# A change to a kernel

A Trainium2 kernel in Tile for eight cores. Each change is traced through the code before it is run; then its result is given, and at the end why.

## The inputs

From the reference program:

~~~python
D_MODEL = 1024
BATCH = 1
SEQ = 512
DEPTH = 1
N_HEADS = 8
HEAD_DIM = 64
ATTN_WIDTH = N_HEADS * HEAD_DIM
IDX_HEADS = 4
IDX_DIM = 64
TOPK_MAX = 256
Q_BLOCK = 128
POOL_WINDOWS = (2, 4, 8, 16)
POOL_GROUPS = 4
POOL_GROUP_DIM = 128
POOL_WIDTH = POOL_GROUPS * POOL_GROUP_DIM
D_FF = 2816
CONV_WIDTH = 3
EPS = 1e-6
N_MOD = 6
IN_SIZES = (ATTN_WIDTH, ATTN_WIDTH, ATTN_WIDTH,
            IDX_HEADS * IDX_DIM, IDX_DIM, IDX_HEADS,
            POOL_WIDTH,
            D_MODEL, D_MODEL)
IN_TOTAL = sum(IN_SIZES)
kernel_name = "hybrid_dsa_pool_convffn_block"
_drawn_inputs = setup_float32
def setup_float32(seed: int = 0) -> dict:
    key = jax.random.key(0)
    ks = jax.random.split(key, 20)
    f = jnp.float32
    D = D_MODEL
    nrm = lambda k, shape, fan: jax.random.normal(k, shape, f) * (fan ** -0.5)
    return {
        "x": jax.random.normal(ks[0], (BATCH, SEQ, D), f),
        "c": jax.random.normal(ks[1], (BATCH, D), f),
        "w_ada": nrm(ks[2], (DEPTH, D, N_MOD * D), D) * 0.5,
        "b_ada": jax.random.normal(ks[3], (DEPTH, N_MOD * D), f) * 0.02,
        "norm1_g": 1.0 + 0.05 * jax.random.normal(ks[4], (DEPTH, D), f),
        "w_in": nrm(ks[5], (DEPTH, D, IN_TOTAL), D),
        "q_norm_g": 1.0 + 0.05 * jax.random.normal(ks[6], (DEPTH, HEAD_DIM), f),
        "k_norm_g": 1.0 + 0.05 * jax.random.normal(ks[7], (DEPTH, HEAD_DIM), f),
        "w_attn_br": nrm(ks[8], (DEPTH, ATTN_WIDTH, D), ATTN_WIDTH),
        "w_pool_grp": nrm(ks[9], (DEPTH, POOL_GROUPS, POOL_GROUP_DIM, POOL_GROUP_DIM), POOL_GROUP_DIM),
        "pool_scale": 1.0 + 0.1 * jax.random.normal(ks[10], (DEPTH, POOL_WIDTH), f),
        "w_pool_br": nrm(ks[11], (DEPTH, POOL_WIDTH, D), POOL_WIDTH),
        "w_out": nrm(ks[12], (DEPTH, D, D), D),
        "norm2_g": 1.0 + 0.05 * jax.random.normal(ks[13], (DEPTH, D), f),
        "w_up": nrm(ks[14], (DEPTH, D, 2 * D_FF), D),
        "conv_w": nrm(ks[15], (DEPTH, CONV_WIDTH, 2 * D_FF), CONV_WIDTH),
        "conv_b": jax.random.normal(ks[16], (DEPTH, 2 * D_FF), f) * 0.02,
        "w_down": nrm(ks[17], (DEPTH, D_FF, D), D_FF),
    }
def setup_float32(seed=0):
    import zlib
    import numpy as np
    out = dict(_drawn_inputs(seed))
    spreads = {}
    factors = {'norm1_g': 3.005,
     'q_norm_g': 8.0,
     'k_norm_g': 8.0,
     'pool_scale': 3.569,
     'norm2_g': 3.736,
     'conv_b': 8.0}
    for name, (base, spread) in spreads.items():
        noise = np.random.default_rng([zlib.crc32(name.encode()), seed]).standard_normal(out[name].shape)
        drawn = base * np.exp(spread * noise) if base else spread * noise
        out[name] = __import__('jax').numpy.asarray(drawn.astype(out[name].dtype))
    for name, factor in factors.items():
        out[name] = (out[name] * factor).astype(out[name].dtype)
    return out
def setup_inputs():
    return {k: jnp.asarray(v).astype(jnp.bfloat16) for k, v in setup_float32(0).items()}
~~~

## The kernel

This version passes the check below. Parts that the changes do not touch are left out, as marked.

~~~python
import ml_dtypes
import numpy as np
import concourse.bass as bass
import concourse.tile as tile
from concourse import mybir
BF = mybir.dt.bfloat16
F32 = mybir.dt.float32
I16 = mybir.dt.int16
I32 = mybir.dt.int32
A = mybir.AluOpType
AF = mybir.ActivationFunctionType
X = mybir.AxisListType.X
# ... lines 13 to 28 left out
def _constants():
    eye = np.eye(128, dtype=np.float32)
    p = np.arange(128)
    ident = np.concatenate([eye, eye[:, :64] + eye[:, 64:]], 1)
# ... lines 33 to 63 left out
    causal = np.zeros((8, 64, 1024), np.float32)
# ... lines 65 to 78 left out
def kernel(tc: tile.TileContext, ins: dict, outs: list) -> None:
    nc = tc.nc
    V, S, T, P = nc.vector, nc.scalar, nc.tensor, nc.gpsimd
    out = outs[0]
    base_d, band_d, causal_d, aug_d, i2f_d, search_d, sel_d = [
        nc.inline_tensor(a, name=n) for a, n in zip(_constants(), ("cbase", "cband", "ccausal", "caug", "ci2f", "csearch", "csel"))
    ]
    with tc.sbuf_pool(name="sb", bufs=1) as sb, tc.psum_pool(name="ps", bufs=1) as pp, tc.manual_schedule():
        def sbt(shape, dt, name, tag=None):
            return sb.tile(shape, dt, name=name, tag=tag or name)
        def bank(i, name, shape=(128, 512), dt=F32):
            return pp.tile(list(shape), dt, name=name, tag=f"bank{i}")
        def load(dst, src):
            nc.sync.dma_start(out=dst, in_=src)
# ... lines 93 to 98 left out
        load(ct[:], ins["c"].rearrange("o p -> p o"))
        wa = sbt([128, 6144], BF, "wa")
        wad = ins["w_ada"][0]
        load(wa[:, 0:2048], wad[:, 0:2048])
        xo = sbt([64, 1024], BF, "xo")
        S.dma_start(out=xo[:], in_=ins["x"][0])
        cb = sbt([128, 256], BF, "cb")
        load(cb[:], base_d[:, :])
        ident, i2, negi = cb[:, 0:128], cb[:, 128:192], cb[:, 192:256]
# ... lines 108 to 110 left out
        S.dma_start(out=veca[0:8, :], in_=rows("norm1_g"))
        S.dma_start(out=veca[8:56, :], in_=rows("b_ada"))
        w_in = ins["w_in"][0].rearrange("(k p) n -> p k n", p=128)
        widx = sbt([128, 8, 324], BF, "widx")
# ... lines 115 to 123 stand in the diff
        kT = sbt([66, 512], BF, "kT")
        band = sbt([128, 272], BF, "band")
        csr = sbt([128, 768], BF, "csr")
        i2b, cntz, takz, later = csr[:, 0:128], csr[0:64, 128:192], csr[0:64, 192:256], csr[:, 256:768]
        csl = sbt([128, 32], F32, "csl")
        wg = sbt([128, 8, 256], BF, "wg")
        vecb = sbt([12, 128], BF, "vecb")
        cvv = sbt([8, 352], BF, "cvv")
# ... lines 132 to 137 left out
        w_down = ins["w_down"][0].rearrange("(r q) n -> q r n", r=8)
        wd = [sbt([128, 8, 1024], BF, f"wd{j}") for j in range(2)]
        def gate(dst):
            P.memset(dst, 0.0)
# ... lines 142 to 147 stand in the diff
            load(gqk[:, 1:2], ins["k_norm_g"].rearrange("o p -> p o"))
            aug = aug_d[bass.ds(pid, 1), :, :].rearrange("o p f -> (o p) f")
            load(qT[64:66, :], aug[:, 0:512])
            load(kT[64:66, :], aug[:, 512:1024])
            load(band[:], band_d[bass.ds(pid, 1), :, :].rearrange("o p f -> (o p) f"))
        def load_branches():
            load(vecb[0:8, :], rows("norm2_g"))
            load(vecb[8:12, :], rows("pool_scale"))
            load(cvv[0:2, :], ins["conv_b"].rearrange("o (h n) -> (o h) n", h=2)[:, bass.ds(pid * 352, 352)])
            cwd = ins["conv_w"][0].rearrange("j (h n) -> j h n", h=2)
            for j in range(3):
                load(cvv[2 + 2 * j : 4 + 2 * j, :], cwd[j, :, bass.ds(pid * 352, 352)])
            for i, off in enumerate((2372, 3396)):
                load(wg[:, :, 128 * i : 128 * i + 128], w_in[:, :, bass.ds(pid * 128 + off, 128)])
            load(wgrp[:], ins["w_pool_grp"][0].rearrange("g c d -> c g d"))
            load(wpb[:], ins["w_pool_br"][0].rearrange("(g d) n -> d g n", d=128))
            load(wa[:, 2048:6144], wad[:, 2048:6144])
            for h in range(2):
                load(wbr[64 * h : 64 * h + 64, :, :], ins["w_attn_br"][0].rearrange("(r d) n -> d r n", d=64))
            for h in range(2):
                load(xh[64 * h : 64 * h + 64, :], ins["x"][0, :, 512 * h : 512 * h + 512])
# ... lines 169 to 171 left out
        def load_down(j, parts):
            n = 128 if j < 2 else 96
            for c in parts:
                load(wd[j][0:n, 2 * c : 2 * c + 2, :], w_down[128 * j : 128 * j + n, 2 * c : 2 * c + 2, :])
        mg1 = sbt([128, 8, 16], F32, "mg1")
        mg2 = sbt([128, 8, 32], F32, "mg2")
# ... lines 178 to 188 left out
        with tc.collective(replica_groups=G, shared_outs=[t[:] for t in shared], sems=17) as cc:
            sems = list(cc.sems)
            warm_count = [0]
            def warm(b, n):
                warm_count[0] += 1
                t = bank(b, f"warm{warm_count[0]}")
                for _ in range(n):
                    T.matmul(t[:], lhsT=zero[:, 0:128], rhs=zero[:], start=True, stop=True)
            def send(dst, src, pattern="R p f -> S p R f"):
                s = sems.pop(0)
                return dst, s, cc.remote_dma_broadcast_einops(dst, src, remote_sem=s, repeat=pattern)
            def send_all(dst, src):
                s = sems.pop(0)
                return dst, s, cc.remote_dma_broadcast_einops(dst, src, remote_sem=s, rearrange="R p S f -> S p R f")
            def recv(handle):
                dst, s, inc = handle
                cc.wait_inc(s, inc, acquire=[dst])
            warm(7, 8)
            sc32 = sbt([128, 1], F32, "sc32")
            S.activation(sc32[:], ct[:], AF.Silu)
            scp = sbt([128, 2], BF, "scp")
            V.tensor_copy(scp[:, 0:1], sc32[:])
            V.tensor_tensor(out=scp[:, 1:2], in0=sc32[:], in1=scp[:, 0:1], op=A.subtract)
            def mod_partials(ps, first, n):
                for t in range(n):
                    for h in range(2):
                        T.matmul(
# ... lines 216 to 225 stand in the diff
            qb = sbt([128, 2, 2, 128], BF, "qb")
            P.memset(qb[:], 0.0)
            junk = sbt([128, 1024], BF, "junk")
            ss = sbt([64, 1], F32, "ss")
# ... lines 230 to 233 left out
            V.tensor_scalar(out=ms[:], in0=ss[:], scalar1=1.0 / 1024, scalar2=EPS, op0=A.mult, op1=A.add)
# ... lines 235 to 238 left out
            for i, step in enumerate(STEPS):
                P.tensor_scalar(out=i2w[:, i, :], in0=i2f[:], scalar1=step, scalar2=0.0, op0=A.mult, op1=A.add)
            dg = sbt([64, 2, 64], BF, "dg")
            V.tensor_scalar(out=dg[:, 0, :], in0=ident[0:64, 0:64], scalar1=rstd[:], scalar2=None, op0=A.mult)
            V.scalar_tensor_tensor(
                out=dg[:, 1, :], in0=ident[0:64, 0:64], scalar=rstd[:], in1=dg[:, 0, :], op0=A.mult, op1=A.subtract
            )
            psv = bank(2, "psv", (128, 56), BF)
# ... lines 247 to 257 stand in the diff
                        stop=h == 1,
                    )
            warm(7, 6)
            mod1 = sbt([128, 16], F32, "mod1")
            V.tensor_reduce(out=mod1[:], in_=mg1[:].rearrange("p r t -> p t r"), op=A.add, axis=X)
            V.tensor_tensor(out=mod1[:], in0=mod1[:], in1=vt[:, 8:24], op=A.add)
            a1 = sbt([128, 8], F32, "a1")
            V.scalar_tensor_tensor(
                out=a1[:], in0=mod1[:, 8:16], scalar=1.0, in1=vt[:, 0:8], op0=A.add, op1=A.mult
            )
# ... lines 268 to 287 stand in the diff
            psk = bank(2, "psk", (128, 64))
            psi = [bank(b, f"psi{m}", (128, 64)) for m, b in enumerate((0, 4))]
            psw = bank(3, "psw", (128, 4))
            def index_keys(which):
                for n in which:
                    src, k = parts[n]
                    for g in range(2):
                        T.matmul(
                            psk[64 * g : 64 * g + 64, :], lhsT=widx[:, k, 256:320], rhs=rows_of(src, k),
                            start=n == 0, stop=n == 15,
                        )
            def index_queries(which):
                for m in range(2):
                    for n in which:
                        src, k = parts[n]
                        T.matmul(
                            psi[m][:], lhsT=widx[:, k, 128 * m : 128 * m + 128], rhs=rows_of(src, k),
                            start=n == 0, stop=n == 15,
                        )
                for n in which:
                    src, k = parts[n]
                    for g in range(2):
                        T.matmul(
# ... lines 311 to 319 stand in the diff
            V.tensor_tensor(out=kp[:, 1, :], in0=psk[:], in1=kp[:, 0, :], op=A.subtract)
            x_ki = send(kiT[:].rearrange("p r h t -> p r (h t)"), kp[:].rearrange("p h t -> p (h t)"))
            x_h = [
                send(hT[:, 4 * i : 4 * i + 4, :, :], hhi[i][:].rearrange("p (k t) -> p k t", k=4), "R p k t -> S p k R t")
                for i in range(2)
            ]
            warm(7, 8)
            for g in range(2):
                rs = slice(64 * g, 64 * g + 64)
                for m in range(2):
                    S.copy(qb[rs, 0, m, rs], psi[m][rs, :])
                    V.tensor_tensor(out=qb[rs, 1, m, rs], in0=psi[m][rs, :], in1=qb[rs, 0, m, rs], op=A.subtract)
            wp = sbt([128, 2], F32, "wp")
# ... lines 333 to 353 stand in the diff
            qk = sbt([128, 4, 128], BF, "qk")
            def project(i, half):
                if i % 2 == 0 and half == 0:
                    psq[i // 2] = bank((0, 1)[i // 2], f"psq{i // 2}")
                p, o = psq[i // 2], 256 * (i % 2)
                for k in range(4 * half, 4 * half + 4):
                    T.matmul(
                        p[:, o : o + 256], lhsT=hT[:, k, 2 * i : 2 * i + 2, :].rearrange("p r t -> p (r t)"),
                        rhs=wq[:, k, :], start=k == 0, stop=k == 7,
                    )
            def squares(i):
                p, o = psq[i // 2], 256 * (i % 2)
                for j in range(2):
                    S.activation(
                        junk[:, 0:64], p[:, o + 64 * j : o + 64 * j + 64], AF.Square, accum_out=ssq[:, i, j : j + 1]
                    )
            def values(j):
                S.copy(
                    vu[:, 2 * j : 2 * j + 2, :], psq[j][:].rearrange("p (i c) -> p i c", i=2)[:, :, 128:256]
                )
            rq = sbt([128, 8], F32, "rq")
            rq2 = sbt([128, 8], F32, "rq2")
            def root():
# ... lines 377 to 383 left out
            def pool():
# ... lines 385 to 395 left out
                S.copy(plo[:], psp[:])
                x_pool.append(send(pooled[:], plo[:]))
            gq32 = sbt([64, 2], F32, "gq32")
            S.activation(gq32[:, 0:1], gqk[:, 0:1], AF.Copy, scale=0.125)
            S.copy(gq32[:, 1:2], gqk[:, 1:2])
            pst = []
            def scale(i):
                for j in range(2):
                    o = 256 * (i % 2) + 64 * j
                    S.activation(
                        qk[:, i, 64 * j : 64 * j + 64], psq[i // 2][:, o : o + 64], AF.Copy,
                        scale=rq2[:, 2 * i + j : 2 * i + j + 1],
                    )
            def turn(i):
                if not pst:
                    pst.append(bank(3, "pst", (64, 2, 512), BF))
                for j in range(2):
# ... lines 413 to 431 stand in the diff
                if half == 0:
                    psg[j] = bank(7, f"psg{j}")
                for k in range(4 * half, 4 * half + 4):
                    T.matmul(
                        psg[j][:], lhsT=wg[:, k, 128 * j : 128 * j + 128], rhs=hT[:, k, :, :],
                        start=k == 0, stop=k == 7,
                    )
                if half:
                    S.activation(tg[:, j, :], psg[j][:], AF.Tanh, scale=0.5)
            wgT = sbt([128, 4, 128], BF, "wgT")
            wps = sbt([128, 4, 128], BF, "wps")
            def groups():
                psgt = bank(5, "psgt", (128, 4, 128), BF)
                for g in range(4):
                    T.transpose(psgt[:, g, :], wgrp[:, g, :], ident)
                S.copy(wgT[:], psgt[:])
                for g in range(4):
                    P.tensor_scalar(
                        out=wps[:, g, :], in0=wpb[:, g, :], scalar1=vt2[:, 8 + g : 9 + g], scalar2=0.0,
                        op0=A.mult, op1=A.add,
                    )
            weff = sbt([64, 8, 128], BF, "weff")
            def pool_weights(b):
                pse = bank(5, f"pse{b}", (64, 4, 128))
                for r in range(4):
                    g, h = (4 * b + r) // 2, r % 2
                    T.matmul(
                        pse[:, r, :], lhsT=wgT[:, g, 64 * h : 64 * h + 64], rhs=wps[:, g, :], start=True, stop=True
                    )
                S.copy(weff[:, 4 * b : 4 * b + 4, :], pse[:])
            psm2 = []
            mp2 = sbt([128, 32], F32, "mp2")
            def rest_of_mod(q):
                if not psm2:
                    psm2.append(bank(4, "psm2", (128, 32)))
# ... lines 467 to 492 stand in the diff
            V.tensor_copy(kb[:], bound[:].bitcast(I16))
            p1 = sbt([128, 1], F32, "p1")
            V.tensor_scalar(out=p1[:], in0=kb[:], scalar1=2.0, scalar2=7.0 - SPAN, op0=A.mult, op1=A.add)
            p2 = sbt([128, 4], F32, "p2")
            V.tensor_scalar(out=p2[:], in0=csl[:, 4:8], scalar1=kb[:], scalar2=None, op0=A.subtract)
            flip = sbt([128, 512], I16, "flip", tag="mg")
            key = sbt([128, 512], I16, "key", tag="h2")
            V.tensor_scalar(
                out=flip[:], in0=sbf[:].bitcast(I16), scalar1=0.0, scalar2=32767.0, op0=A.is_lt, op1=A.mult
# ... lines 502 to 504 left out
            V.tensor_scalar(out=e0[:], in0=sg[:], scalar1=-256.0, scalar2=None, op0=A.is_ge)
            T.matmul(pn[:, 1:2], lhsT=i2b, rhs=e0[:], start=True, stop=True)
# ... lines 507 to 509 left out
            V.tensor_scalar(out=ep[:], in0=pn[:, 1:2], scalar1=1.5, scalar2=p1[:], op0=A.is_ge, op1=A.mult)
            V.tensor_scalar(out=t4[0][:], in0=p2[:], scalar1=ep[:], scalar2=None, op0=A.add)
            nz = sbt([64, 2], F32, "nz")
            rz = sbt([64, 1], F32, "rz")
# ... lines 514 to 516 left out
            work1 = sbt([64, 512], F32, "work1", tag="r1")
            psz, psr = [], []
            def zeros1():
                psz.append(bank(4, "psz", (128, 4, 64), BF))
                for j in range(4):
                    T.transpose(psz[0][:, j, :], z[:, 128 * j : 128 * j + 128], ident[0:64, 0:64])
                S.copy(zT[:], psz[0][:])
            def zeros2():
                psr.append(bank(5, "psr", (64, 512)))
                for j in range(4):
                    T.matmul(
                        psr[0][:, 128 * j : 512], lhsT=zT[:, j, :], rhs=later[:, 0 : 512 - 128 * j],
                        start=j == 0, stop=False,
                    )
                T.matmul(psr[0][:], lhsT=cntz, rhs=z[:], start=False, stop=True)
            def zeros3():
                S.activation(zs[:], psr[0][:], AF.Sign, bias=rz[:], scale=-1.0)
# ... lines 534 to 543 stand in the diff
                ind = sbt([128, 3], BF, f"ind{i}")
                S.activation(ja[:], key[:], AF.Sign, bias=t4[i][:, 2:3], scale=-1.0, accum_out=acc[:, 2:3])
                for c in range(2):
                    V.tensor_scalar(
# ... lines 548 to 567 stand in the diff
                for c in range(3):
# ... lines 569 to 585 stand in the diff
            )
            above = sbt([64, 512], BF, "above", tag="finb")
            ch = sbt([64, 1], F32, "ch")
            V.tensor_scalar(
                out=above[:], in0=key[0:64, :], scalar1=hi[:], scalar2=None, op0=A.is_gt, op1=A.add, accum_out=ch[:]
            )
            work = sbt([64, 512], F32, "work")
            V.scalar_tensor_tensor(
                out=work[:], in0=above[:], scalar=TAKEN, in1=work1[:], op0=A.mult, op1=A.add
            )
            more = sbt([64, 4], F32, "more")
            V.tensor_scalar(
                out=more[:, 0:1], in0=ch[:], scalar1=128.0, scalar2=nz[:, 1:2], op0=A.subtract, op1=A.mult
# ... lines 599 to 601 left out
            V.max(m8[:], work[:])
            V.tensor_scalar(
                out=sent[:], in0=csl[0:64, 24:32], scalar1=more[:, 0:1], scalar2=HUGE, op0=A.is_ge, op1=A.mult
            )
            V.tensor_scalar(out=more[:, 1:2], in0=more[:, 0:1], scalar1=0.0, scalar2=8.0, op0=A.max, op1=A.min)
            V.tensor_tensor(out=more[:, 2:3], in0=more[:, 0:1], in1=more[:, 1:2], op=A.not_equal)
            V.tensor_tensor(out=m8[:], in0=m8[:], in1=sent[:], op=A.add)
            V.match_replace(work[:], m8[:], work[:], TAKEN)
            T.matmul(pn[0:1, 6:7], lhsT=more[:, 2:3], rhs=csl[0:64, 3:4], start=True, stop=True)
# ... lines 611 to 635 stand in the diff
                T.matmul(pssc[i][:, 0:w], lhsT=qT[:, 128 * i : 128 * i + 128], rhs=kT[:, 0:w], start=True, stop=False)
# ... lines 637 to 643 stand in the diff
                for h in range(2):
                    T.matmul(
                        pssc[i][64 * h : 64 * h + 64, 0:w], lhsT=negi[0:64, :], rhs=mk[:, 2 * i + h, 0:w],
                        start=False, stop=True,
                    )
            recv(x_pool[0])
            psyp = bank(2, "psyp")
            def pool_branch(half):
                for r in range(4 * half, 4 * half + 4):
                    T.matmul(psyp[:], lhsT=weff[:, r, :], rhs=pooled[:, r, :], start=r == 0, stop=r == 7)
# ... lines 654 to 660 left out
            pso = bank(4, "pso", (128, 256))
# ... lines 662 to 687 left out
            def send_o(h):
                rs = slice(64 * h, 64 * h + 64)
                V.tensor_copy(ob[rs, :], pso[rs, :])
                return send(oall[rs], ob[rs, :])
# ... lines 692 to 696 left out
            S.copy(pT[:, 3, :, :], pspt[3][:])
# ... lines 698 to 703 left out
            S.copy(pT[:, 1, 0:2, :], pspt[1][:, 0:2, :])
            x_o = [send_o(1)]
            flip_p(0)
            V.tensor_copy(pT[:, 0, 0, :], pspt[0][:, 0, :])
            attend(1)
# ... lines 709 to 714 stand in the diff
            recv(x_mg2)
            mod2 = sbt([128, 32], F32, "mod2")
            V.tensor_reduce(out=mod2[:], in_=mg2[:].rearrange("p r t -> p t r"), op=A.add, axis=X)
            V.tensor_tensor(out=mod2[:], in0=mod2[:], in1=vt[:, 24:56], op=A.add)
            b2 = mod2[:, 8:16]
            a2 = sbt([128, 8], F32, "a2")
            V.scalar_tensor_tensor(
                out=a2[:], in0=mod2[:, 16:24], scalar=1.0, in1=vt2[:, 0:8], op0=A.add, op1=A.mult
            )
            gb = sbt([128, 2, 8], BF, "gb")
            S.activation(gb[:, 0, :], mod2[:, 0:8], AF.Copy, scale=0.5)
            S.copy(gb[:, 1, :], mod2[:, 24:32])
            grow = sbt([128, 2, 512], F32, "grow")
            def gate_rows(j):
                psgr = bank((3, 7)[j], f"psgr{j}")
                for h in range(2):
                    for k in range(4):
                        T.matmul(
                            psgr[64 * h : 64 * h + 64, 128 * k : 128 * k + 128],
                            lhsT=gb[:, j, 4 * h + k : 4 * h + k + 1].to_broadcast([128, 64]),
                            rhs=ident, start=True, stop=True,
                        )
# ... lines 737 to 745 stand in the diff
                for r in range(8):
                    T.matmul(
                        psy[:], lhsT=wbr[64 * h : 64 * h + 64, r, :], rhs=oall[64 * h : 64 * h + 64, r, :],
                        start=r == 0, stop=r == 7,
                    )
                cs = slice(256 * h, 256 * h + 256)
                V.scalar_tensor_tensor(
                    out=mt[:, cs], in0=tg[:, 0, cs], scalar=1.0, in1=psy[:], op0=A.add, op1=A.mult
# ... lines 754 to 760 stand in the diff
            pso2 = bank(0, "pso2")
            for k in range(8):
                for h in range(2):
                    T.matmul(
# ... lines 765 to 767 left out
            warm(6, 6)
            x1 = sbt([128, 512], F32, "x1")
            x1b = sbt([128, 512], BF, "x1b")
            xg = sbt([128, 512], F32, "xg", tag="s0")
            ss2 = sbt([128, 2], F32, "ss2")
            for c in range(2):
                cs = slice(256 * c, 256 * c + 256)
                V.tensor_tensor(out=xg[:, cs], in0=grow[:, 0, cs], in1=pso2[:, cs], op=A.mult)
                V.tensor_tensor(out=x1b[:, cs], in0=xg[:, cs], in1=xh[:, cs], op=A.add)
                S.activation(junk[:, cs], x1b[:, cs], AF.Square, accum_out=ss2[:, c : c + 1])
            pss2 = bank(1, "pss2", (128, 1))
            for c in range(2):
                T.matmul(pss2[:], lhsT=i2f[:], rhs=ss2[:, c : c + 1], start=c == 0, stop=c == 1)
            ms2 = sbt([128, 1], F32, "ms2")
            V.tensor_scalar(out=ms2[:], in0=pss2[:], scalar1=1.0 / 1024, scalar2=EPS, op0=A.mult, op1=A.add)
            rstd2 = sbt([128, 1], F32, "rstd2")
            P.tensor_tensor(out=rstd2[:], in0=ms2[:], in1=mhalf[:, 0:1], op=A.pow)
            warm(6, 4)
            dg2 = sbt([128, 64], BF, "dg2")
            V.tensor_scalar(out=dg2[:], in0=i2, scalar1=rstd2[:], scalar2=None, op0=A.mult)
            h2 = sbt([128, 8, 64], BF, "h2")
            x_h2 = []
            for h in range(2):
                psh = bank((2, 3)[h], f"psh{h}", (128, 4, 64))
                for k in range(4):
                    T.matmul(
# ... lines 794 to 811 stand in the diff
            wd.append(sbt([128, 8, 1024], BF, "wd2", tag="wout"))
            gate(wd[2][0:1, 0, 0:1])
            load_down(2, range(4))
            P.tensor_tensor(out=x1[:], in0=xg[:], in1=xh[:], op=A.add)
            warm(2, 10)
            psu = {}
            order = [(j, h) for j in range(3) for h in range(2)]
            for b, jh in zip((0, 4, 5, 6, 7, 1), order):
                psu[jh] = bank(b, f"psu{jh[0]}{jh[1]}")
            def up(jh, half, tokens=slice(0, 512)):
                j, h = jh
                n = 128 if j < 2 else 96
                c0 = 352 * h + 128 * j
                for k in range(4):
                    kk = 4 * half + k
                    T.matmul(
                        psu[jh][0:n, tokens], lhsT=wup[:, kk, c0 : c0 + n],
                        rhs=h2T[half][:, tokens.start // 64 : tokens.stop // 64, 64 * k : 64 * k + 64],
                        start=kk == 0, stop=kk == 7,
                    )
            act = sbt([128, 3, 512], BF, "act", tag="wg")
            cva = sbt([128, 6, 512], F32, "cva", tag="wa")
            saa = sbt([128, 2, 512], F32, "saa", tag="pexp")
            x_a = {}
            def conv(j):
# ... lines 837 to 853 stand in the diff
            psd = bank(2, "psd")
            def down(j):
                n = 128 if j < 2 else 96
                for r in range(8):
                    for h in range(2):
                        T.matmul(
                            psd[64 * h : 64 * h + 64, :], lhsT=actA[j][0:n, r, :],
                            rhs=wd[j][0:n, r, 512 * h : 512 * h + 512],
# ... lines 862 to 869 stand in the diff
                down(j)
            fin = sbt([128, 512], F32, "fin", tag="r1")
            finb = sbt([128, 2, 256], BF, "finb")
            x_f = []
            for c in range(2):
                cs = slice(256 * c, 256 * c + 256)
                V.tensor_tensor(out=fin[:, cs], in0=grow[:, 1, cs], in1=psd[:, cs], op=A.mult)
                V.tensor_tensor(out=finb[:, c, :], in0=fin[:, cs], in1=x1[:, cs], op=A.add)
                x_f.append(send(fall[c][:], finb[:, c, :]))
# ... lines 879 to 883 left out
~~~

## The check

Each version is built for the chip and then run in the instruction-level simulator with its race detector on. The run must end, and the outputs must be finite and agree with the reference within bounds. A version can fail by a data race, a semaphore race, a deadlock, NaN or inf, wrong values, a read of memory that it has not written, or a refusal by the build. The simulator fills memory that was never written with NaN and refuses most reads of bytes that still belong to an earlier tile. Tile gives a tile its slot at its first write; tiles of one tag take their slots in the order in which the code first writes them, while other ready work may be reordered; a deadlock over slots is found when the kernel is built.

## Change 1, to the kernel above

~~~diff
--- before.py
+++ after.py
@@ -115,9 +115,7 @@
         load(widx[:], w_in[:, :, 1536:1860])
         pid = nc.sync.partition_id()
         causal = sbt([64, 1024], BF, "causal")
-        load(causal[:], causal_d[bass.ds(pid, 1), :, :].rearrange("o p f -> (o p) f"))
         i2f = sbt([128, 128], F32, "i2f")
-        load(i2f[:], i2f_d[:, :])
         wq = sbt([128, 8, 256], BF, "wq")
         gqk = sbt([64, 2], BF, "gqk")
         qT = sbt([66, 512], BF, "qT")
@@ -142,6 +140,8 @@
         def load_heads():
             for i, off in enumerate((0, 512, 1024, 1860)):
                 load(wq[:, :, 64 * i : 64 * i + 64], w_in[:, :, bass.ds(pid * 64 + off, 64)])
+            load(causal[:], causal_d[bass.ds(pid, 1), :, :].rearrange("o p f -> (o p) f"))
+            load(i2f[:], i2f_d[:, :])
             load(csr[:], search_d[:, :])
             load(csl[:], sel_d[bass.ds(pid, 1), :, :].rearrange("o p f -> (o p) f"))
             load(gqk[:, 0:1], ins["q_norm_g"].rearrange("o p -> p o"))
@@ -216,10 +216,13 @@
                             ps[:, t : t + 1], lhsT=wa[:, 128 * (first + t) : 128 * (first + t) + 128],
                             rhs=scp[:, h : h + 1], start=h == 0, stop=h == 1,
                         )
-            psm = bank(0, "psm", (128, 16))
-            mod_partials(psm, 0, 16)
+            psm = bank(0, "psm", (128, 32))
+            for t in range(16):
+                T.matmul(
+                    psm[:, 2 * t : 2 * t + 2], lhsT=wa[:, 128 * t : 128 * t + 128], rhs=scp[:], start=True, stop=True
+                )
             mp1 = sbt([128, 16], F32, "mp1")
-            V.tensor_copy(mp1[:], psm[:])
+            V.tensor_reduce(out=mp1[:], in_=psm[:].rearrange("p (t h) -> p t h", h=2), op=A.add, axis=X)
             x_mg1 = send(mg1[:], mp1[:])
             gate(wq[0:1, 0, 0:1])
             load_heads()
@@ -247,11 +250,11 @@
             T.transpose(psv[:], veca[:], ident[0:56, 0:56])
             vt = sbt([128, 56], F32, "vt")
             S.copy(vt[:], psv[:])
-            psx = bank(1, "psx")
+            psx = [bank(b, f"psx{i}", (128, 256)) for i, b in enumerate((1, 5))]
             for k in range(8):
                 for h in range(2):
                     T.matmul(
-                        psx[:, 64 * k : 64 * k + 64],
+                        psx[k // 4][:, 64 * (k % 4) : 64 * (k % 4) + 64],
                         lhsT=xo[:, 128 * k : 128 * k + 128],
                         rhs=dg[:, h, :],
                         start=h == 0,
@@ -268,20 +271,19 @@
             h32 = [sbt([128, 256], F32, f"h32{i}") for i in range(2)]
             hhi = [sbt([128, 256], BF, f"hhi{i}") for i in range(2)]
             hlo = [sbt([128, 256], BF, f"hlo{i}") for i in range(2)]
-            for i in range(2):
-                for j in range(4):
-                    k = 4 * i + j
-                    dst, src = h32[i][:, 64 * j : 64 * j + 64], psx[:, 64 * k : 64 * k + 64]
-                    if j < 2 + i:
-                        V.tensor_scalar(
-                            out=dst, in0=src, scalar1=a1[:, k : k + 1], scalar2=mod1[:, k : k + 1],
-                            op0=A.mult, op1=A.add,
-                        )
-                    else:
-                        S.activation(dst, src, AF.Identity, scale=a1[:, k : k + 1], bias=mod1[:, k : k + 1])
-                S.copy(hhi[i][:], h32[i][:])
-            for i in range(2):
-                V.tensor_tensor(out=hlo[i][:], in0=h32[i][:], in1=hhi[i][:], op=A.subtract)
+            def spread(column):
+                return column.rearrange("p (k o) -> p k o", o=1).to_broadcast([128, 4, 64])
+            def blocks(t):
+                return t[:].rearrange("p (k t) -> p k t", k=4)
+            V.tensor_tensor(out=blocks(h32[0]), in0=blocks(psx[0]), in1=spread(a1[:, 0:4]), op=A.mult)
+            V.tensor_tensor(out=blocks(h32[0]), in0=blocks(h32[0]), in1=spread(mod1[:, 0:4]), op=A.add)
+            V.tensor_copy(hhi[0][:], h32[0][:])
+            V.tensor_tensor(out=hlo[0][:], in0=h32[0][:], in1=hhi[0][:], op=A.subtract)
+            for k in range(4, 8):
+                c = slice(64 * k - 256, 64 * k - 192)
+                S.activation(h32[1][:, c], psx[1][:, c], AF.Identity, scale=a1[:, k : k + 1], bias=mod1[:, k : k + 1])
+            S.copy(hhi[1][:], h32[1][:])
+            V.tensor_tensor(out=hlo[1][:], in0=h32[1][:], in1=hhi[1][:], op=A.subtract)
             parts = [(src, k) for src in (hhi, hlo) for k in range(8)]
             def rows_of(src, k):
                 return src[k // 4][:, 64 * (k % 4) : 64 * (k % 4) + 64]
@@ -311,9 +313,9 @@
                             psw[64 * g : 64 * g + 64, :], lhsT=rows_of(src, k), rhs=widx[:, k, 320:324],
                             start=n == 0, stop=n == 15,
                         )
-            index_keys(range(0, 8))
+            index_keys(range(0, 4))
             index_queries(range(0, 4))
-            index_keys(range(8, 16))
+            index_keys(range(4, 16))
             index_queries(range(4, 16))
             kp = sbt([128, 2, 64], BF, "kp")
             S.copy(kp[:, 0, :], psk[:])
@@ -333,21 +335,25 @@
             for g in range(2):
                 rs = slice(64 * g, 64 * g + 64)
                 V.tensor_copy(wp[rs, :], psw[rs, :].rearrange("p (j g) -> p j g", g=2)[:, :, g])
+            dwp = sbt([128, 2, 128], F32, "dwp")
+            for j in range(2):
+                V.tensor_scalar(out=dwp[:, j, :], in0=i2f[:], scalar1=wp[:, j : j + 1], scalar2=None, op0=A.mult)
+            awp = sbt([128, 2], F32, "awp")
+            V.scalar_tensor_tensor(out=awp[:], in0=wp[:], scalar=-1.0, in1=wp[:], op0=A.mult, op1=A.max)
             recv(x_ki)
             for x in x_h:
                 recv(x)
             gate(vecb[0:1, 0:1])
             load_branches()
-            load_down(0, range(4))
+            load_down(0, range(2))
             psl = [bank((5, 1)[j], f"psl{j}") for j in range(2)]
             for j in range(2):
                 for n, (qh, kh) in enumerate(((0, 0), (1, 0), (0, 1))):
                     T.matmul(psl[j][:], lhsT=qb[:, qh, j, :], rhs=kiT[:, :, kh, :], start=n == 0, stop=n == 2)
-            s0 = sbt([128, 512], F32, "s0")
+            r0 = sbt([128, 512], F32, "r0", tag="s0")
             r1 = sbt([128, 512], F32, "r1")
-            V.tensor_scalar(out=s0[:], in0=psl[0][:], scalar1=0.0, scalar2=wp[:, 0:1], op0=A.max, op1=A.mult)
-            S.activation(r1[:], psl[1][:], AF.Relu)
-            V.scalar_tensor_tensor(out=s0[:], in0=r1[:], scalar=wp[:, 1:2], in1=s0[:], op0=A.mult, op1=A.add)
+            S.activation(r0[:], psl[0][:], AF.Relu)
+            V.tensor_scalar(out=r1[:], in0=psl[1][:], scalar1=0.0, scalar2=None, op0=A.max)
             psq = {}
             ssq = sbt([128, 4, 2], F32, "ssq")
             vu = sbt([128, 4, 128], BF, "vu")
@@ -413,19 +419,16 @@
                     T.transpose(pst[0][:, j, 128 * i : 128 * i + 128], qk[:, i, 64 * j : 64 * j + 64], ident)
             def heads(j):
                 S.activation((qT, kT)[j][0:64, :], pst[0][:, j, :], AF.Copy, scale=gq32[:, j : j + 1])
-            vt2 = sbt([128, 12], F32, "vt2")
-            vt3 = sbt([128, 3, 8], F32, "vt3")
+            vtb = sbt([128, 36], F32, "vtb")
+            vt2, vt3 = vtb[:, 0:12], vtb[:, 12:36].rearrange("p (j r) -> p j r", j=3)
             def vectors():
-                psv2 = bank(3, "psv2", (128, 12), BF)
-                T.transpose(psv2[:], vecb[:], ident[0:12, 0:12])
-                S.copy(vt2[:], psv2[:])
-                psv3 = bank(3, "psv3", (128, 3, 8), BF)
+                psv2 = bank(4, "psv2", (128, 36), BF)
+                T.transpose(psv2[:, 0:12], vecb[:], ident[0:12, 0:12])
                 for j in range(3):
                     n = 128 if j < 2 else 96
-                    T.transpose(psv3[0:n, j, :], cvv[:, 128 * j : 128 * j + n], ident[0:8, 0:8])
-                for j in range(3):
-                    n = 128 if j < 2 else 96
-                    S.copy(vt3[0:n, j, :], psv3[0:n, j, :])
+                    T.transpose(psv2[0:n, 12 + 8 * j : 20 + 8 * j], cvv[:, 128 * j : 128 * j + n], ident[0:8, 0:8])
+                S.copy(vtb[:, 0:28], psv2[:, 0:28])
+                S.copy(vtb[0:96, 28:36], psv2[0:96, 28:36])
             tg = sbt([128, 2, 512], F32, "tg")
             psg = {}
             def gates(j, half):
@@ -467,26 +470,28 @@
                 mod_partials(psm2[0][:, 8 * q : 8 * q + 8], 16 + 8 * q, 8)
                 if q == 3:
                     S.copy(mp2[:], psm2[0][:])
+            pss = bank(6, "pss")
+            T.matmul(pss[:], lhsT=i2b[0:64, :], rhs=causal[:, 0:512], start=True, stop=False)
+            for j, r in enumerate((r0, r1)):
+                T.matmul(pss[:], lhsT=dwp[:, j, :], rhs=r[:], start=False, stop=j == 1)
+            most = sbt([128, 2], F32, "most")
+            for j, r in enumerate((r0, r1)):
+                V.tensor_reduce(out=most[:, j : j + 1], in_=r[:], op=A.max, axis=X)
+            am = sbt([128, 2], BF, "am")
+            V.tensor_tensor(out=am[:], in0=most[:], in1=awp[:], op=A.mult)
+            pn = bank(2, "pn", (128, 8))
+            for j in range(2):
+                T.matmul(pn[:, 0:1], lhsT=i2b, rhs=am[:, j : j + 1], start=j == 0, stop=j == 1)
             for half in range(2):
                 project(0, half)
-            am = sbt([128, 1], BF, "am")
-            V.tensor_reduce(out=am[:], in_=s0[:], op=A.max, axis=X, apply_absolute_value=True)
-            pss = bank(6, "pss")
-            T.matmul(pss[:], lhsT=i2b[0:64, :], rhs=causal[:, 0:512], start=True, stop=False)
-            T.matmul(pss[:], lhsT=i2f[:], rhs=s0[:], start=False, stop=True)
-            pn = bank(2, "pn", (128, 8))
-            T.matmul(pn[:, 0:1], lhsT=i2b, rhs=am[:], start=True, stop=True)
-            squares(0)
-            for half in range(2):
-                project(1, half)
-            project(2, 0)
+            project(1, 0)
             sbf = sbt([128, 512], BF, "sbf", tag="x1b")
             S.copy(sbf[:], pss[:])
             scr = sbt([128, 4, 512], BF, "scr", tag="grow")
             ja, jb, z, zsel = scr[:, 0, :], scr[:, 1, :], scr[0:64, 2, :], scr[0:64, 3, :]
             sg = sbt([128, 1], F32, "sg")
             S.activation(ja[:], pss[:], AF.Sign, bias=csl[:, 0:1], accum_out=sg[:])
-            squares(1)
+            squares(0)
             bound = sbt([128, 1], BF, "bound")
             V.tensor_copy(bound[:], pn[:, 0:1])
             kb = sbt([128, 1], F32, "kb")
@@ -534,10 +539,10 @@
                 S.activation(zsel[:], zs[:], AF.Relu, scale=-TAKEN)
                 P.tensor_tensor(out=work1[:], in0=work0[:], in1=zsel[:], op=A.subtract)
             gaps = [
-                [lambda: project(2, 1), lambda: project(3, 0), lambda: project(3, 1), lambda: squares(2), vectors],
-                [zeros1, lambda: squares(3), lambda: values(0), root, lambda: warm(3, 4), zeros2],
-                [zeros3, lambda: values(1), lambda: gates(0, 0), lambda: warm(3, 1)],
-                [groups, lambda: scale(0), lambda: gates(0, 1)],
+                [zeros1, lambda: project(1, 1), lambda: project(2, 0), lambda: project(2, 1), lambda: squares(1)],
+                [lambda: values(0), zeros2, lambda: squares(2), lambda: warm(3, 1)],
+                [lambda: project(3, 0), lambda: project(3, 1), zeros3, vectors],
+                [lambda: squares(3), lambda: values(1), root, groups, lambda: gates(0, 0)],
             ]
             for i in range(4):
                 acc = sbt([128, 3], F32, f"acc{i}")
@@ -548,20 +553,11 @@
                         out=jb[:], in0=key[:], scalar1=t4[i][:, c : c + 1], scalar2=None, op0=A.is_le, op1=A.add,
                         accum_out=acc[:, c : c + 1],
                     )
-                if i == 0:
-                    V.tensor_scalar(
-                        out=nz[:, 0:1], in0=pn[0:64, 1:2], scalar1=1.0, scalar2=csl[0:64, 1:2],
-                        op0=A.not_equal, op1=A.mult,
-                    )
-                    V.tensor_scalar(out=nz[:, 1:2], in0=nz[:, 0:1], scalar1=-1.0, scalar2=None, op0=A.mult)
-                    V.tensor_scalar(
-                        out=rz[:], in0=sg[0:64, :], scalar1=-0.5, scalar2=-128.0 - 1023.5, op0=A.mult, op1=A.add
-                    )
                 if i < 3:
                     pre = sbt([128, 4], F32, f"pre{i}")
                     V.tensor_tensor(out=pre[:], in0=t4[i][:], in1=csl[:, 12 + 4 * i : 16 + 4 * i], op=A.add)
                 V.tensor_tensor(out=ind[:], in0=acc[:], in1=csl[:, 8:11], op=A.is_le)
-                if i == 0:
+                if i == 1:
                     S.copy(work0[:], pss[0:64, :])
                 for step in gaps[i]:
                     step()
@@ -569,17 +565,25 @@
                     T.matmul(
                         pn[:, 2 + i : 3 + i], lhsT=i2w[:, i, :], rhs=ind[:, c : c + 1], start=c == 0, stop=c == 2
                     )
+                if i == 0:
+                    V.tensor_scalar(
+                        out=rz[:], in0=sg[0:64, :], scalar1=-0.5, scalar2=-128.0 - 1023.5, op0=A.mult, op1=A.add
+                    )
+                if i == 2:
+                    V.tensor_scalar(
+                        out=nz[:, 0:1], in0=pn[0:64, 1:2], scalar1=1.0, scalar2=csl[0:64, 1:2],
+                        op0=A.not_equal, op1=A.mult,
+                    )
+                    V.tensor_scalar(out=nz[:, 1:2], in0=nz[:, 0:1], scalar1=-1.0, scalar2=None, op0=A.mult)
                 if i < 3:
                     V.tensor_tensor(
                         out=t4[i + 1][:], in0=pre[:], in1=pn[:, 2 + i : 3 + i].to_broadcast([128, 4]), op=A.add
                     )
+            gates(0, 1)
             pool()
-            for i in (1, 2, 3):
+            for i in range(2):
                 scale(i)
-            for half in range(2):
-                gates(1, half)
-            for q in range(2):
-                rest_of_mod(q)
+            warm(7, 2)
             hi = sbt([64, 1], F32, "hi")
             V.scalar_tensor_tensor(
                 out=hi[:], in0=pn[0:64, 5:6], scalar=t4[3][0:64, 3:4], in1=nz[:, 0:1], op0=A.add, op1=A.mult
@@ -611,25 +615,31 @@
             flag = sbt([1, 1], I32, "flag")
             S.copy(flag[:], pn[0:1, 6:7])
             wide = nc.values_load(flag[:], engines=[mybir.EngineType.DVE], min_val=0, max_val=64)
+            mask = sbt([64, 512], BF, "mask")
+            def make_mask():
+                V.scalar_tensor_tensor(
+                    out=mask[:], in0=work[:], scalar=csl[0:64, 2:3], in1=causal[:, 512:1024], op0=A.is_gt, op1=A.max
+                )
+            make_mask()
             with tc.If(wide > 0):
                 for i in range(16):
                     src = work0 if i == 0 else work
                     V.max(m8[:], src[:])
                     V.match_replace(work[:], m8[:], src[:], TAKEN)
-            mask = sbt([64, 512], BF, "mask")
-            V.scalar_tensor_tensor(
-                out=mask[:], in0=work[:], scalar=csl[0:64, 2:3], in1=causal[:, 512:1024], op0=A.is_gt, op1=A.max
-            )
+                make_mask()
             x_mk = send(mk[:], mask[:])
+            for i in (2, 3):
+                scale(i)
             for i in range(4):
                 turn(i)
             for j in range(2):
                 heads(j)
-            for q in (2, 3):
-                rest_of_mod(q)
-            x_mg2 = send(mg2[:], mp2[:])
+            for half in range(2):
+                gates(1, half)
             gate(wout[0:1, 0, 0:1])
             load(wout[:], ins["w_out"][0].rearrange("(k p) n -> p k n", p=128))
+            for q in range(4):
+                rest_of_mod(q)
             pssc = [bank(b, f"pssc{i}") for i, b in enumerate((4, 3, 0, 1))]
             for i in (3, 2, 0, 1):
                 w = 128 * (i + 1)
@@ -637,7 +647,7 @@
             for b in range(2):
                 pool_weights(b)
             S.activation(tiny[:], tiny[:], AF.Exp)
-            warm(7, 4)
+            x_mg2 = send(mg2[:], mp2[:])
             recv(x_mk)
             for i in (3, 2, 1, 0):
                 w = 128 * (i + 1)
@@ -709,6 +719,8 @@
             attend(0)
             x_o.append(send_o(0))
             S.activation(tiny[:], tiny[:], AF.Silu)
+            gate(wd[0][0:1, 4, 0:1])
+            load_down(0, range(2, 4))
             warm(6, 4)
             yp = sbt([128, 512], F32, "yp")
             V.scalar_tensor_tensor(out=yp[:], in0=tg[:, 1, :], scalar=1.0, in1=psyp[:], op0=A.add, op1=A.mult)
@@ -737,9 +749,6 @@
                 S.copy(grow[:, j, :], psgr[:])
             mg = sbt([128, 512], BF, "mg")
             mt = sbt([128, 512], F32, "mt")
-            for j in range(2):
-                gate_rows(j)
-            warm(6, 5)
             for h, x in zip((1, 0), x_o):
                 recv(x)
                 psy = bank((4, 5)[h], f"psy{h}", (128, 256))
@@ -754,7 +763,9 @@
                 )
                 V.tensor_tensor(out=mg[:, cs], in0=mt[:, cs], in1=yp[:, cs], op=A.add)
             x_m = send_all(mT[:], mg[:].rearrange("p (s t) -> p s t", s=8))
-            warm(6, 6)
+            for j in range(2):
+                gate_rows(j)
+            warm(6, 4)
             recv(x_m)
             gate(wd[1][0:1, 0, 0:1])
             load_down(1, range(4))
@@ -794,18 +805,15 @@
                         psh[:, k, :], lhsT=x1b[64 * h : 64 * h + 64, 128 * k : 128 * k + 128],
                         rhs=dg2[64 * h : 64 * h + 64, :], start=True, stop=True,
                     )
-                for k in range(4):
-                    kk = 4 * h + k
-                    if k % 2:
-                        V.tensor_scalar(
-                            out=h2[:, kk, :], in0=psh[:, k, :], scalar1=a2[:, kk : kk + 1],
-                            scalar2=b2[:, kk : kk + 1], op0=A.mult, op1=A.add,
+                if h:
+                    for k in range(4):
+                        S.activation(
+                            h2[:, 4 + k, :], psh[:, k, :], AF.Identity, scale=a2[:, 4 + k : 5 + k],
+                            bias=b2[:, 4 + k : 5 + k],
                         )
-                    else:
-                        S.activation(
-                            h2[:, kk, :], psh[:, k, :], AF.Identity, scale=a2[:, kk : kk + 1],
-                            bias=b2[:, kk : kk + 1],
-                        )
+                else:
+                    V.tensor_tensor(out=blocks(h32[0]), in0=psh[:], in1=spread(a2[:, 0:4]), op=A.mult)
+                    V.tensor_tensor(out=h2[:, 0:4, :], in0=blocks(h32[0]), in1=spread(b2[:, 0:4]), op=A.add)
                 x_h2.append(send(h2T[h][:], h2[:, 4 * h : 4 * h + 4, :].rearrange("p k t -> p (k t)")))
             for x in x_h2:
                 recv(x)
@@ -837,17 +845,23 @@
                 n = 128 if j < 2 else 96
                 t = [cva[0:n, 2 * j + h, :] for h in range(2)]
                 sa = saa[0:n, j % 2, :]
+                def taps(h, lo, hi):
+                    u = psu[(j, h)]
+                    S.activation(
+                        t[h][:, lo:hi], u[0:n, lo:hi], AF.Identity, scale=vt3[0:n, j, 6 + h : 7 + h],
+                        bias=vt3[0:n, j, h : h + 1],
+                    )
+                    for back, row in ((1, 4), (2, 2)):
+                        c = slice(max(lo, back), hi)
+                        V.scalar_tensor_tensor(
+                            out=t[h][:, c], in0=u[0:n, c.start - back : c.stop - back],
+                            scalar=vt3[0:n, j, row + h : row + h + 1], in1=t[h][:, c], op0=A.mult, op1=A.add,
+                        )
                 for h in range(2):
-                    u = psu[(j, h)]
+                    if j and h:
+                        up((j, h), 0)
                     up((j, h), 1)
-                    S.activation(
-                        t[h], u[0:n, :], AF.Identity, scale=vt3[0:n, j, 6 + h : 7 + h], bias=vt3[0:n, j, h : h + 1]
-                    )
-                    for back, row in ((1, 4), (2, 2)):
-                        V.scalar_tensor_tensor(
-                            out=t[h][:, back:512], in0=u[0:n, 0 : 512 - back],
-                            scalar=vt3[0:n, j, row + h : row + h + 1], in1=t[h][:, back:512], op0=A.mult, op1=A.add,
-                        )
+                    taps(h, 0, 512)
                 S.activation(sa, t[0], AF.Silu)
                 V.tensor_tensor(out=act[0:n, j, :], in0=sa, in1=t[1], op=A.mult)
                 x_a[j] = send_all(actA[j][0:n], act[0:n, j, :].rearrange("p (s t) -> p s t", s=8))
@@ -862,8 +876,9 @@
                             start=(j == 0 and r == 0), stop=(j == 2 and r == 7),
                         )
             for j in range(3):
-                for h in range(2):
-                    up((j, h), 0)
+                up((j, 0), 0)
+                if j == 0:
+                    up((j, 1), 0)
                 conv(j)
             for j in range(3):
                 recv(x_a[j])
~~~

### Trace

1. The diff, hunk by hunk.
 - `causal` and `i2f` loads move into `load_heads()`.
 - `psm` becomes (128, 32) in bank 0, two columns per block, with a reduce into `mp1`.
 - `psx` splits into two tiles, banks 1 and 5.
 - The h1 modulation uses `spread` and `blocks` on V for half 0, and S for half 1.
 - `index_keys` is re-split.
 - `dwp` and `awp` are new. `load_down(0, range(2))` is shortened. `s0` becomes `r0`, tag "s0".
 - `vt2`/`vt3` become views of `vtb`; `psv2` is (128, 36) BF in bank 4.
 - The score matmuls, `most`, `am`, `pn` and `project`/`squares` are reordered.
 - `gaps` is reshuffled, and the `nz`, `rz`, `work0` writes move.
 - Gates, scales and `rest_of_mod` move; `warm(7, 2)` is new.
 - `make_mask` runs before and inside the `If`. `x_mg2` is sent later.
 - `wd[0]` parts 2 and 3 load later. `gate_rows` moves after `x_m`.
 - The h2 modulation reuses `h32[0]`. `conv` gains `taps`, with a new order of `up`.

2. Moved loads. The first printed reader of `i2f` is `P.tensor_scalar(out=i2w[:, i, :], in0=i2f[:]...)`, after `load_heads()`; `causal` is first read at the `pss` matmul. Could Pool wait on a load that waits on Pool? The load sits behind `gate(wq[0:1, 0, 0:1])`, a memset issued earlier on Pool than `i2w`. No cycle. `pid` is assigned before the call.

3. `psm`. For t=0 columns 0:2, t=7 columns 14:16, t=15 columns 30:32, with rhs `scp[:]` [128,2]. Every matmul has start=True, which clears the bank's bits but not its data, and nothing accumulates later. `"p (t h) -> p t h"` sums hi and lo, which the old accumulation did. All 32 columns are written before the reduce.

4. `psx`. k=0..3 go to tile 0 columns 0..255, k=4..7 to tile 1. Each h pair is start then stop, consecutive. Bank 5's next tile is `psl[0]`, first written after the `psx[1]` activations in the code. Half 0: `psx*a1` then `+mod1`, only one PSUM input on V, with a stride-0 inner dim on a SBUF operand. `spread(a1[:, 0:4])` is [128,4,1] to [128,4,64], matching `blocks`. Half 1: k=4 gives c=0:64, k=7 gives 192:256. All of `h32`, `hhi`, `hlo` are written before use.

5. Index order. Keys n=0..3, queries 0..3, keys 4..15, queries 4..15: each n once, start at 0, stop at 15. `psk`, `psi[0]`, `psi[1]`, `psw` lie in banks 2, 0, 4, 3, so interleaved open groups do not clear one another; inside `psk` and `psw` the two g halves are different quadrants, which the Trainium skill's PSUM page calls independent.

6. Scores. Old: sum over p of i2f[p,m]·(w0·relu0+w1·relu1). New: `dwp[:, j, :]` = i2f·wp[:, j], multiplied by r_j, summed for j=0,1 in `pss`; algebraically the same, in fp32. `am` = max(r_j)·|wp_j| as two columns, accumulated into `pn[:, 0:1]`. `awp` = max(-wp, wp) = |wp|. Does the bound still bound? By the triangle inequality it is at least the former one, so it is looser. `kb` can rise, moving the search window. SPAN and STEPS are left out, so the slack cannot be counted; the `wide` path still rebuilds `work` from `work0` when the count is too low. This stays a small risk.

7. `r0`/`r1` slots. "s0" next goes to `xg`, much later. "r1" next goes to `work1`, written in `zeros3` (gap 2), after the matmul and the reduce for j=1 read `r1`. Closed.

8. `project`. `project(0, *)`, `project(1, 0)`, then `squares(0)` reads `psq[0]` columns 0:128 while the group at 256:512 is open. Does the start of `project(1, 0)` damage columns 0:256? It clears bits only; group 0 has stopped and its data stays. Is a read beside an open group allowed? The PSUM page permits even a synchronised read of a partial sum on the hardware; here the columns read belong to group 0, which has stopped, and Tile orders same-bank accesses within `psq[0]`. `project(1, 1)` in gap 0 then accumulates onto set bits; no other start falls in bank 0 between.

9. Gaps by hand.
 - i=0: `zeros1` (bank 4, after `psi[1]`), `project(1,1)`, `project(2,*)` in bank 1 after `psl[1]`, `squares(1)`; then `rz`.
 - i=1: `work0` copied from `pss`; `values(0)`, `zeros2` (bank 5, after `psl[0]`), `squares(2)`, a warm in bank 3.
 - i=2: `project(3,*)`; `zeros3` reads `psr`, `rz`, `work0`, all written; `vectors` in bank 4 after `zT` was copied; then `nz`.
 - i=3: `squares(3)`, `values(1)`, `root` with all eight `ssq`; `groups` in bank 5 after `psr` was read, using `vt2`; `gates(0, 0)`.
 The write of `z` is in a left-out part; the printed gaps never held it, so it does not depend on this order. `nz` is printed as read only in `hi` and `more`, after the loop.

10. `vtb`. Transposes fill columns 0:12, 12:20, 20:28 on 128 partitions and 28:36 on 96. The copies take `[:, 0:28]` and `[0:96, 28:36]`, exactly what was written. BF byte starts 0, 24, 40, 56 are word-aligned and the counts even, which satisfies the PSUM page's pairing rule for transposes. `vt3[0:n, 2, :]` reads 96 rows. The S copies write fp32 SBUF.

11. After the loop. `gates(0, 1)` finishes and its Tanh reads bank 7 before `warm(7, 2)` takes it; `psg1` comes afterwards. The bank in `pool()` is left out, but `psq[0]` was live across `pool()` before too, through `scale(1)`, and `psq[1]` likewise. `scale(2)`, `scale(3)` precede their `turn`s. `psm2` in bank 4 is copied at q=3 before `pssc[0]` is written there.

12. `make_mask`. `mask` is written unconditionally on V, and again inside the `If`, on V, the one engine named in `values_load`. Can `x_mk` read a stale or half-written mask? `send(mk[:], mask[:])` follows the block, and Tile schedules the block as a unit and tracks its writes; the untaken path leaves the first mask, from the same `work` as formerly. The taken path rebuilds `work`, then the mask. No gap on the printed lines, though a DMA reading a conditional write is new.

13. Collective order. Semaphores pop as mg1, ki, h, h, pool, mk, mg2, as before: `x_mg2` was already after `x_mk`. No pop is added. `recv(x_mg2)` still follows its send. The send needs `mp2`, which needs the `wa` load made in `load_branches`; no wait points backwards.

14. Weights. `load_down(0, range(2))` fills rows 0:4; the later gate touches row 4, and parts 2, 3 fill 4:8, overwriting the memset. `down(0)` is after both.

15. `gate_rows` after `x_m`. `gb` is ready; banks 3 and 7 are used once each and `psy` holds 4 and 5. `grow` takes the slot of `scr`, whose printed reads are over, and is read by `xg` afterwards.

16. h2. `h32[0]` has its own tag and was last read for `hlo`; it is rewritten before being read. `psh[:]` is [128,4,64], matching; `h2[:, 0:4, :]` and columns 4..7 are all written before the sends.

17. `conv`. j=0: both first halves outside, second halves inside. j=1, 2: h=0 first half outside, h=1 first half inside before its second. Each of six psu groups gets kk=0..7 in order, each in its own bank. `taps(h, 0, 512)`: back=1 gives 1:512 from 0:511, back=2 gives 2:512 from 0:510, as formerly.

18. Forecast. No printed access lacks a prior writer, no bank is taken early, and the algebra holds. The riskiest new access is the DMA read of `mask` after the conditional rewrite, closed by `x_mk = send(mk[:], mask[:])` standing after the block under Tile's dependency tracking; the looser bound is second. A pass is expected.

Verdict before the run: it passes the check (chance of passing: 82 in 100).

### Result

The version passed the check.

## Why change 1 passed

A near version read memory that it had not written, or went out of bounds:

~~~text
concourse.bass_interp.WorkerFailure: Worker process crashed during simulation: 2 (exit code 1), 3 (exit code 1), 5 (exit code 1), 6 (exit code 1), 7 (exit code 1)
Worker 2 raised RuntimeError: Attempt to read data for sbuf tensor vt2_453 (id: 82) accessed memory that's uninitialized
(The other workers' errors are in this exception's `raised`, and on stderr.)
~~~

From that version to this one:

~~~diff
--- before.py
+++ after.py
@@ -420,17 +420,14 @@
             def heads(j):
                 S.activation((qT, kT)[j][0:64, :], pst[0][:, j, :], AF.Copy, scale=gq32[:, j : j + 1])
-            vt2 = sbt([128, 12], F32, "vt2")
-            vt3 = sbt([128, 3, 8], F32, "vt3")
+            vtb = sbt([128, 36], F32, "vtb")
+            vt2, vt3 = vtb[:, 0:12], vtb[:, 12:36].rearrange("p (j r) -> p j r", j=3)
             def vectors():
-                psv2 = bank(4, "psv2", (128, 12), BF)
-                T.transpose(psv2[:], vecb[:], ident[0:12, 0:12])
-                S.copy(vt2[:], psv2[:])
-                psv3 = bank(4, "psv3", (128, 3, 8), BF)
+                psv2 = bank(4, "psv2", (128, 36), BF)
+                T.transpose(psv2[:, 0:12], vecb[:], ident[0:12, 0:12])
                 for j in range(3):
                     n = 128 if j < 2 else 96
-                    T.transpose(psv3[0:n, j, :], cvv[:, 128 * j : 128 * j + n], ident[0:8, 0:8])
-                for j in range(3):
-                    n = 128 if j < 2 else 96
-                    S.copy(vt3[0:n, j, :], psv3[0:n, j, :])
+                    T.transpose(psv2[0:n, 12 + 8 * j : 20 + 8 * j], cvv[:, 128 * j : 128 * j + n], ident[0:8, 0:8])
+                S.copy(vtb[:, 0:28], psv2[:, 0:28])
+                S.copy(vtb[0:96, 28:36], psv2[0:96, 28:36])
             tg = sbt([128, 2, 512], F32, "tg")
             psg = {}
@@ -545,5 +542,5 @@
                 [zeros1, lambda: project(1, 1), lambda: project(2, 0), lambda: project(2, 1), lambda: squares(1)],
                 [lambda: values(0), zeros2, lambda: squares(2), lambda: warm(3, 1)],
-                [lambda: project(3, 0), lambda: project(3, 1), zeros3],
+                [lambda: project(3, 0), lambda: project(3, 1), zeros3, vectors],
                 [lambda: squares(3), lambda: values(1), root, groups, lambda: gates(0, 0)],
             ]
@@ -587,5 +584,4 @@
             for i in range(2):
                 scale(i)
-            vectors()
             warm(7, 2)
             hi = sbt([64, 1], F32, "hi")
~~~

The easiest place to break was the timing of `vectors()`. It writes the bytes behind `vt2`, and `groups` reads them in `scalar1=vt2[:, 8 + g : 9 + g]` when it scales `wps`. The change keeps `groups` in the last gap list and takes `vectors` out of the first, so `vectors` must still be called before `groups`, in the last list or in an earlier one.

This version ends the third list with `zeros3, vectors]`, and the fourth list then holds `groups`. `S.copy(vtb[:, 0:28], psv2[:, 0:28])` therefore comes before the read in the traced code, and Tile orders the read behind it.

In the near version `vectors()` stood after the loop, following `scale(i)`, while `groups` already ran in the fourth list. The read was traced with no earlier write, so there was nothing for Tile to order it behind. The message, "sbuf tensor vt2_453 ... accessed memory that's uninitialized", names that tensor; it does not name the instruction, but `groups` is the only printed reader of `vt2` before that call. The rule, that a read needs an earlier write, comes from the check and the code.

The merge into `vtb` is a second difference. Its copies fill columns 0 to 27 on 128 partitions and 28 to 35 on 96, as the separate tiles were filled, so it does not explain the message.

On a chip. No chip run of this version is shown, and a pass in the simulator leaves that open.

The trace in hindsight. The forecast was right. Step 9 decided it: it places `vectors` at i=2 and `groups` at i=3 "using `vt2`", the order the near version lacked. Step 18 ranked the mask send and the looser bound as riskiest and did not name this order.

Step 9 is false in saying `nz` "is printed as read only in `hi` and `more`, after the loop": `nz` is also read where it is built, in `in0=nz[:, 0:1]` for `nz[:, 1:2]`, inside the loop at i=2. That read follows its write.

Steps 6, 9 and 11 leaned on lines left out: SPAN and STEPS, the write of `z`, and the bank in `pool()`. The pass settles those doubts for the simulated input.

To carry over. When steps are moved between lists of deferred calls, list each tile a step reads and find the call that writes it earlier in the new order, since Tile can order a read only behind a write already traced.
